# A change to a kernel

A Trainium2 kernel in Tile. Each change is traced through the code before it is run; then its result is given, and at the end why.

## The inputs

From the reference program:

~~~python
D_MODEL = 1024
BATCH = 1
SEQ = 256
DEPTH = 2
HEAD_DIM = 64
N_HEADS = D_MODEL // HEAD_DIM
MIX_WIDTH = N_HEADS * HEAD_DIM
N_MIXERS = 3
Q_BLOCK = 128
ROPE_THETA = 10000.0
EPS = 1e-6
NEG_INF = -1e30
BIG = 1e30
SCALE = HEAD_DIM ** -0.5
NSA_KV_HEADS = 4
NSA_CMP_LEN = 32
NSA_CMP_STRIDE = 16
NSA_SLC_LEN = 64
NSA_TOPK = 16
NSA_WINDOW = 512
NSA_Q_BLOCK = 64
A_IN = MIX_WIDTH + 6 * NSA_KV_HEADS * HEAD_DIM + 3 * N_HEADS + MIX_WIDTH
SWA_KV_HEADS = 2
SWA_WINDOW = 128
B_IN = MIX_WIDTH + 2 * SWA_KV_HEADS * HEAD_DIM + MIX_WIDTH
C_IN = 3 * MIX_WIDTH + N_HEADS + MIX_WIDTH
kernel_name = 'hybrid_nsa_swasink_fox_trunk'
_drawn_inputs = setup_inputs
def setup_inputs(seed: int = 0) -> dict:
    key = jax.random.key(seed)
    keys = iter(jax.random.split(key, 32))
    n_a, n_b, n_c = layer_counts()
    def nrm(shape, scale):
        return scale * jax.random.normal(next(keys), shape, jnp.float32)
    def gain(shape):
        return 1.0 + nrm(shape, 0.02)
    cmp_flat = NSA_CMP_LEN * HEAD_DIM
    return {
        'x': nrm((BATCH, SEQ, D_MODEL), 1.0),
        'positions': jnp.broadcast_to(jnp.arange(SEQ, dtype=jnp.int32), (BATCH, SEQ)),
        'norm_gains': gain((DEPTH, D_MODEL)),
        'a_w_in': nrm((n_a, D_MODEL, A_IN), D_MODEL ** -0.5),
        'a_q_gain': gain((n_a, HEAD_DIM)),
        'a_k_gain': gain((n_a, 3, HEAD_DIM)),
        'a_cmp_pos': nrm((n_a, 2, NSA_CMP_LEN, HEAD_DIM), 0.1),
        'a_cmp_w1': nrm((n_a, 2, cmp_flat, HEAD_DIM), cmp_flat ** -0.5),
        'a_cmp_w2': nrm((n_a, 2, HEAD_DIM, HEAD_DIM), HEAD_DIM ** -0.5),
        'a_w_out': nrm((n_a, MIX_WIDTH, D_MODEL), MIX_WIDTH ** -0.5),
        'b_w_in': nrm((n_b, D_MODEL, B_IN), D_MODEL ** -0.5),
        'b_q_gain': gain((n_b, HEAD_DIM)),
        'b_k_gain': gain((n_b, HEAD_DIM)),
        'b_sinks': nrm((n_b, N_HEADS), 0.5),
        'b_w_out': nrm((n_b, MIX_WIDTH, D_MODEL), MIX_WIDTH ** -0.5),
        'c_w_in': nrm((n_c, D_MODEL, C_IN), D_MODEL ** -0.5),
        'c_forget_bias': 4.0 + nrm((n_c, N_HEADS), 0.5),
        'c_q_gain': gain((n_c, HEAD_DIM)),
        'c_k_gain': gain((n_c, HEAD_DIM)),
        'c_w_out': nrm((n_c, MIX_WIDTH, D_MODEL), MIX_WIDTH ** -0.5),
    }
def setup_inputs(seed=0):
    import zlib
    import numpy as np
    out = dict(_drawn_inputs(seed))
    spreads = {}
    factors = {'norm_gains': 7.527,
     'a_q_gain': 8.0,
     'a_k_gain': 8.0,
     'a_cmp_pos': 4.287,
     'b_q_gain': 8.0,
     'b_k_gain': 8.0,
     'b_sinks': 62.347}
    for name, (base, spread) in spreads.items():
        noise = np.random.default_rng([zlib.crc32(name.encode()), seed]).standard_normal(out[name].shape)
        drawn = base * np.exp(spread * noise) if base else spread * noise
        out[name] = jnp.asarray(drawn.astype(out[name].dtype))
    for name, factor in factors.items():
        out[name] = (out[name] * factor).astype(out[name].dtype)
    return out
~~~

## The kernel

This version passes the check below.

~~~python
from contextlib import ExitStack
import numpy as np
import concourse.bass as bass
import concourse.tile as tile
from concourse import mybir
from concourse.masks import make_identity
from concourse._compat import with_exitstack
F32 = mybir.dt.float32
F32R = mybir.dt.float32r
BF = mybir.dt.bfloat16
I32 = mybir.dt.int32
AF = mybir.ActivationFunctionType
ALU = mybir.AluOpType
AX = mybir.AxisListType
PSUM = bass.MemoryType.PSUM
T = 256
D = 1024
HD = 64
NH = 16
EPS = 1e-6
NEG = -1e30
HP, HPZ, HPS, HPT, HPQ, HPF = 200, 200, 0, 100, 0, 0
RSC, QLO = 'p', 'd'
WPS = ('d', 'd', 'd', 'd', 'd', 'd', 'd', 'd', 'd')
PHASES = (4, 13, 23, 29, 37, 43, 49, 55)
PSC0 = 'dp'
PSC1 = 'pp'
PSL = 'pppd'
SQE = 'aaaa'
RSK, KLO = 'p', 'dp'
OZH, QHI, KHI = 'a', 'a', 'a'
KTM = 'pd'
ZE = 'dp'
OZL, RTE, SSE = 'd', 'p', 'd'
NQS, NW1, NWARM, NRAW, NWHL, NP, NPT = 2, 4, 13, 5, 5, 11, 3
TWO_PI_1 = 6.28125
TWO_PI_2 = float((np.float32(2 * np.pi - 6.28125).view(np.int32) & np.int32(-4096)).view(np.float32))
TWO_PI_3 = float(np.float32(2 * np.pi - 6.28125 - TWO_PI_2))
INV_2PI = float(np.float32(1.0 / (2 * np.pi)))
MAGIC = 12582912.0
PI_LOW = 3.1415925
class Pool:
    def __init__(self, eng):
        self.eng = eng
    def tensor_tensor(self, out, a, b, op):
        self.eng.tensor_tensor(out, a, b, op=op)
    def tensor_scalar(self, out, a, s0, s1, op0, op1=None):
        if op1 is None:
            s1, op1 = 1.0, ALU.mult
        self.eng.tensor_scalar(out, a, s0, s1, op0=op0, op1=op1)
    def memset(self, out, value):
        self.eng.memset(out, value)
    def tensor_copy(self, out, a):
        self.eng.tensor_scalar(out, a, 1.0, 1.0, op0=ALU.mult, op1=ALU.mult)
def swap_halves(ap, n):
    p, h, d = ap.ap
    return bass.AP(tensor=ap.tensor, offset=ap.offset + 32, ap=[list(p), list(h), [-32, 2], [1, 32]])
def halves(ap):
    return ap.rearrange("p n (a b) -> p n a b", a=2)
@with_exitstack
def tile_hybrid_trunk(ctx: ExitStack, tc: tile.TileContext, x, positions, norm_gains, a_w_in, a_cmp_pos,
                      a_cmp_w2, a_w_out, b_w_in, b_w_out, small, cmp_w1, out):
    nc = tc.nc
    pool = Pool(nc.gpsimd)
    ENG = {'d': nc.vector, 'p': pool}
    xd = x[0]
    outd = out[0]
    awi, awo, bwi, bwo = a_w_in[0], a_w_out[0], b_w_in[0], b_w_out[0]
    const = ctx.enter_context(tc.tile_pool(name="const", bufs=1))
    wpool = ctx.enter_context(tc.tile_pool(name="wpool", bufs=NWHL))
    work = ctx.enter_context(tc.tile_pool(name="work", bufs=2))
    ps_s = ctx.enter_context(tc.tile_pool(name="ps_s", bufs=2, space=PSUM))
    ps_t = ctx.enter_context(tc.tile_pool(name="ps_t", bufs=2, space=PSUM))
    ps_a = ctx.enter_context(tc.tile_pool(name="ps_a", bufs=1, space=PSUM))
    def bank(name, tag="s"):
        return ps_s.tile([128, 512], F32, name=name, tag=tag)
    def banks(name, tag="acc"):
        return [bank(f"{name}{h}", tag) for h in range(2)]
    def mm(o, l, r, start, stop):
        nc.tensor.matmul(o, lhsT=l, rhs=r, start=start, stop=stop)
    warm = work.tile([128, 256], BF, name="warm", tag="sq", bufs=1)
    nc.gpsimd.memset(warm, 0.0)
    def warm_up(n):
        pw = bank("pw", "acc")
        for i in range(n):
            mm(pw[:, 0:256], warm[:, 0:128], warm, True, True)
    def load_x(name):
        xt = work.tile([128, 2, D], F32, name=name, tag="big", bufs=1)
        for h in range(2):
            nc.sync.dma_start(xt[:, h], xd[h * 128:(h + 1) * 128, :])
        return [xt[:, h] for h in range(2)]
    nload, NLOW = [0], 4
    npt = [0]
    WHS = ('aap', 'a', 'aad', 'aad', 'a', 'a', 'a', 'a', 'a')
    PTE = 'a'
    def copy_to(eng, dst, src):
        if eng == 'a':
            nc.scalar.activation(dst, src, AF.Copy)
        else:
            ENG[eng].tensor_copy(dst, src)
    def load_raw(w, k0, nk, c0, n, step=None):
        raw = wpool.tile([128, nk, n], F32, name="wraw", tag="wraw", bufs=NRAW)
        for k in range(0, nk, step or nk):
            ks = slice((k0 + k) * 128, (k0 + k + (step or nk)) * 128)
            nc.sync.dma_start(raw[:, k:k + (step or nk)], w[ks, c0:c0 + n].rearrange("(k p) n -> p k n", p=128))
        return raw
    def split_w(raw, step=None):
        wh = wpool.tile(list(raw.shape), F32R, name="wh", tag="wh")
        wl = wpool.tile(list(raw.shape), F32R, name="wl", tag="wl")
        with tc.high_priority(offset=HP if nload[0] >= NLOW else 0):
            hp_ = WHS[sum(nload[0] >= n for n in PHASES)]
            for k in range(0, raw.shape[1], step or raw.shape[1]):
                ks = slice(k, k + (step or raw.shape[1]))
                copy_to(hp_[nload[0] % len(hp_)], wh[:, ks], raw[:, ks])
            pat = WPS[sum(nload[0] >= n for n in PHASES)]
            eng = pat[nload[0] % len(pat)]
            nload[0] += 1
            cut = {'d': raw.shape[1], 'p': 0, 'b': raw.shape[1] // 2}[eng]
            cuts = [(nc.vector, slice(0, cut)), (pool, slice(cut, raw.shape[1]))]
            if step:
                cuts = [((nc.vector, pool)[k >= cut], slice(k, k + 1)) for k in range(raw.shape[1])]
            for e_, ks in cuts:
                if ks.stop > ks.start:
                    e_.tensor_tensor(wl[:, ks], raw[:, ks], wh[:, ks].bitcast(F32), op=ALU.subtract)
        return wh, wl
    def load_w(w, k0, nk, c0, n):
        return split_w(load_raw(w, k0, nk, c0, n))
    xt0 = work.tile([128, 2, D], F32, name="x", tag="big", bufs=1)
    xh = [xt0[:, h] for h in range(2)]
    grows = work.tile([16, 128], F32, name="grows", tag="rt2")
    posi = const.tile([128, 2], I32, name="posi")
    sm = work.tile([128, 432], F32, name="sm", tag="zt", bufs=1)
    first_w = []
    FK = 1
    def early(c):
        if c in "abcd":
            h, n = "abcd".index(c) // 2, "abcd".index(c) % 2
            nc.sync.dma_start(xh[h][:, 512 * n:512 * n + 512], xd[128 * h:128 * h + 128, 512 * n:512 * n + 512])
        elif c == "g":
            nc.sync.dma_start(grows, norm_gains.rearrange("l (k p) -> (l k) p", p=128))
        elif c == "p":
            nc.sync.dma_start(posi, positions.rearrange("o (h p) -> p (o h)", p=128))
        elif c == "m":
            nc.sync.dma_start(sm, bass.AP(tensor=small.tensor, offset=small.offset, ap=[[0, 128], [1, 432]]))
        else:
            n = len(first_w)
            first_w.append(load_raw(awi, 2 * n, 2, 1024, 512, 1 if n < FK else None))
    for c in 'acgwbdmpww':
        early(c)
    warm_up(NWARM)
    ident0 = work.tile([128, 128], F32, name="ident0", tag="rt1")
    make_identity(nc, ident0)
    identr = const.tile([128, 128], F32R, name="identr")
    nc.vector.tensor_copy(identr, ident0)
    ident = identr.bitcast(F32)
    gT = const.tile([128, 16], F32, name="gT")
    pg = ps_t.tile([128, 16], F32, name="pg", tag="pt")
    nc.tensor.transpose(pg, grows, ident[0:16, 0:16])
    nc.vector.tensor_copy(gT, pg)
    mask = const.tile([128, 512], F32, name="mask")
    cmask = const.tile([128, 2, 16], F32, name="cmask")
    valid = const.tile([128, 1], F32, name="valid")
    hmask = const.tile([64, 4], F32, name="hmask")
    def make_masks():
        nc.gpsimd.memset(mask, 0.0)
        nc.gpsimd.memset(cmask, 0.0)
        for c in (128, 384):
            nc.gpsimd.affine_select(out=mask[:, c:c + 128], in_=mask[:, c:c + 128], pattern=[[-1, 128]],
                                    compare_op=ALU.is_ge, fill=NEG, base=0, channel_multiplier=1)
        nc.gpsimd.affine_select(out=mask[:, 0:128], in_=mask[:, 0:128], pattern=[[1, 128]], compare_op=ALU.is_gt, fill=NEG,
                                base=0, channel_multiplier=-1)
        nc.gpsimd.affine_select(out=cmask, in_=cmask, pattern=[[128, 2], [-16, 16]], compare_op=ALU.is_ge, fill=NEG,
                                base=-31, channel_multiplier=1)
        nc.gpsimd.memset(valid, 1.0)
        nc.gpsimd.affine_select(out=valid, in_=valid, pattern=[[0, 1]], compare_op=ALU.is_ge, fill=0.0, base=-31,
                                channel_multiplier=1)
        nc.gpsimd.memset(hmask, 0.5)
        nc.gpsimd.affine_select(out=hmask, in_=hmask, pattern=[[-16, 4]], compare_op=ALU.is_ge, fill=0.0, base=0,
                                channel_multiplier=1)
        nc.gpsimd.affine_select(out=hmask, in_=hmask, pattern=[[16, 4]], compare_op=ALU.is_ge, fill=0.0, base=15,
                                channel_multiplier=-1)
    halfpi = const.tile([128, 1], F32, name="halfpi")
    nc.gpsimd.memset(halfpi, float(np.pi / 2))
    mhalf = const.tile([128, 1], F32, name="mhalf")
    nc.gpsimd.memset(mhalf, -0.5)
    def rsqrt(dst, src, a, b):
        shape = list(src.shape)
        m = work.tile(shape, F32, name="rs_m", tag="rs_m")
        y = work.tile(shape, F32, name="rs_y", tag="rs_y")
        t = work.tile(shape, F32, name="rs_t", tag="rs_t")
        nc.vector.tensor_scalar(m, src, a, b, op0=ALU.mult, op1=ALU.add)
        nc.vector.tensor_scalar(t.bitcast(I32), m.bitcast(I32), 1, None, op0=ALU.logical_shift_right)
        nc.vector.tensor_scalar(y.bitcast(I32), t.bitcast(I32), -1.0, 1597463007.0, op0=ALU.mult, op1=ALU.add)
        for i in range(3):
            nc.vector.tensor_tensor(t, y, y, op=ALU.mult)
            nc.vector.scalar_tensor_tensor(t, t, -0.5, m, op0=ALU.mult, op1=ALU.mult)
            nc.vector.scalar_tensor_tensor(dst if i == 2 else y, t, 1.5, y, op0=ALU.add, op1=ALU.mult)
    def row_rsqrt(dst, s0, s1, a):
        ss = work.tile(list(dst.shape), F32, name="rs_h", tag="rs_h")
        nc.vector.tensor_tensor(ss, s0, s1, op=ALU.add)
        rsqrt(dst, ss, a, EPS)
    def split(hi, lo, src, first, second):
        copy_to(first, hi, src)
        ENG[second].tensor_tensor(lo, src, hi.bitcast(F32), op=ALU.subtract)
    GE = 'ad'
    def norm_transpose(xt, layer, hT, h, ns=(0, 1)):
        for n in ns:
            pt = ps_t.tile([128, 4, 128], F32, name="ptn", tag="pt")
            for k in range(4):
                nc.tensor.transpose(pt[:, k], xt[:, (4 * n + k) * 128:(4 * n + k + 1) * 128], ident)
            for k in range(4):
                kk = 4 * n + k
                gk = gT[:, 8 * layer + kk:8 * layer + kk + 1]
                hi = hT[:, 0, kk, h * 128:(h + 1) * 128]
                if GE[kk % len(GE)] == 'a':
                    nc.scalar.activation(hi, pt[:, k], AF.Copy, scale=gk)
                else:
                    nc.vector.tensor_scalar(hi, pt[:, k], gk, None, op0=ALU.mult)
                nc.vector.scalar_tensor_tensor(hT[:, 1, kk, h * 128:(h + 1) * 128], pt[:, k], gk, hi.bitcast(F32),
                                               op0=ALU.mult, op1=ALU.subtract)
    def spread(r):
        rows = work.tile([128, T], F32, name="rrows", tag="rrows", bufs=1)
        ones = work.tile([128, 128], F32, name="ones", tag="rt2")
        nc.vector.memset(ones, 1.0)
        pr = ps_t.tile([128, T], F32, name="pr", tag="pt")
        for h in range(2):
            dg = work.tile([128, 128], F32, name="dg", tag="rt1")
            nc.vector.tensor_scalar(dg, ident, r[:, h:h + 1], None, op0=ALU.mult)
            mm(pr[:, h * 128:(h + 1) * 128], ones, dg, True, True)
        nc.scalar.activation(rows, pr, AF.Copy)
        return rows
    def proj(acc, hT, h, w, nk, k0):
        wh, wl = w
        for k in range(nk):
            hh = hT[:, 0, k0 + k, h * 128:(h + 1) * 128]
            hl = hT[:, 1, k0 + k, h * 128:(h + 1) * 128]
            for i, (s, m) in enumerate(((hh, wh), (hh, wl), (hl, wh))):
                mm(acc, s, m[:, k, :], k0 + k == 0 and i == 0, k0 + k == 7 and i == 2)
    def sumsq(dst, ps, n, r):
        sq = work.tile([128, n, HD], F32, name="sq", tag="sq", bufs=1)
        nc.scalar.activation(sq, ps, AF.Square, scale=r)
        ENG[SSE].tensor_reduce(dst, sq, axis=AX.X, op=ALU.add)
    def rope_terms(ps, n, h, tab, eng='d'):
        t1 = work.tile([128, n, HD], F32, name="rt1", tag="rt1")
        t2 = work.tile([128, n, HD], F32, name="rt2", tag="rt2")
        if tab is None:
            c = trig0[:, h, 2, None, None, :].to_broadcast([128, n, 2, 32])
            s = trig0[:, h, None, 0:2, :].to_broadcast([128, n, 2, 32])
        else:
            c = halves(tabc[:, h, tab:tab + 1]).to_broadcast([128, n, 2, 32])
            s = halves(tabs[:, h, tab:tab + 1]).to_broadcast([128, n, 2, 32])
        nc.vector.tensor_tensor(halves(t1), halves(ps), c, op=ALU.mult)
        ENG[eng].tensor_tensor(halves(t2), swap_halves(ps, n), s, op=ALU.mult)
        return t1, t2
    def dup(ap, n):
        return ap[:, :, None, :].to_broadcast([128, n, 2, HD])
    def heads(ap):
        return ap.rearrange("p (n d) -> p n d", d=HD)
    def q_prep(pss, tab, qTs, h0, rf, nrq):
        ssq = work.tile([128, 2, 8], F32, name="qssq", tag="qssq")
        ts = [rope_terms(pss[h], 8, h, tab, 'd') for h in range(2)]
        for h in range(2):
            sumsq(ssq[:, h], pss[h], 8, rf[:, h:h + 1])
        for h in range(2):
            t1, t2 = ts[h]
            ENG[RTE].tensor_tensor(t1, t1, t2, op=ALU.add)
            qs = work.tile([128, 8, 2, HD], F32R, name="qs", tag="qs", bufs=NQS)
            split(qs[:, :, 0, :], qs[:, :, 1, :], t1, QHI, QLO)
            for b in range(2):
                pt = ps_t.tile([128, 4, 128], F32R, name="ptq", tag="pt")
                for i in range(4):
                    nc.tensor.transpose(pt[:, i], qs[:, 4 * b + i].rearrange("p a d -> p (a d)"), identr)
                nc.scalar.activation(qTs[h][:, h0 + 4 * b:h0 + 4 * b + 4, :], pt, AF.Copy)
        root = work.tile([128, 2, 8], F32, name="qr", tag="qr")
        pool.tensor_scalar(ssq, ssq, 1.0, HD * EPS, op0=ALU.mult, op1=ALU.add)
        pool.tensor_tensor(root, ssq, mhalf[:, :, None].to_broadcast([128, 2, 8]), op=ALU.pow)
        pool.tensor_scalar(nrq[:, :, h0:h0 + 8], root, -1.0, 1.0, op0=ALU.mult, op1=ALU.mult)
    def k_prep(pss, ng, tab, kt, c0, rf):
        ssq = work.tile([128, 2, ng], F32, name="kssq", tag="kssq")
        r = work.tile([128, 2, ng], F32, name="kr", tag="kr")
        for h in range(2):
            sumsq(ssq[:, h], pss[h], ng, rf[:, h:h + 1])
        ts = [rope_terms(pss[h], ng, h, tab, 'd') for h in range(2)]
        rsqrt(r, ssq, 1.0 / HD, EPS)
        for h in range(2):
            t1, t2 = ts[h]
            ENG[RTE].tensor_tensor(t1, t1, t2, op=ALU.add)
            ENG[RSK].tensor_tensor(t1, t1, r[:, h, :, None].to_broadcast([128, ng, HD]), op=ALU.mult)
            kp = work.tile([128, 2, ng, 2, HD], F32R, name="kp", tag="qs", bufs=NQS)
            for part in range(2):
                ks = kp[:, part]
                if part == 0:
                    if KHI == 'a':
                        nc.scalar.activation(ks, dup(t1, ng), AF.Copy)
                    else:
                        for a in range(2):
                            ENG[KHI].tensor_copy(ks[:, :, a], t1)
                else:
                    for a in range(2):
                        ENG[KLO[a]].tensor_tensor(ks[:, :, a], t1, kp[:, 0, :, a].bitcast(F32), op=ALU.subtract)
                pt = ps_t.tile([128, ng, 128], F32R, name="ptk", tag="pt")
                for g in range(ng):
                    nc.tensor.transpose(pt[:, g], ks[:, g].rearrange("p a d -> p (a d)"), identr)
                nc.scalar.activation(kt[:, part, :, c0[h]:c0[h] + 128], pt, AF.Copy)
    def z_gate(hT, wd, c0, zt, g, rows):
        pz = ps_a.tile([128, 2, T], F32, name="pz", tag="pz")
        for c in range(2):
            w = load_w(wd, 0, 8, c0 + 128 * (2 * g + c), 128)
            for k in range(8):
                sh, sl = w[0][:, k, :], w[1][:, k, :]
                for i, (s, m) in enumerate(((sh, hT[:, 0, k]), (sh, hT[:, 1, k]), (sl, hT[:, 0, k]))):
                    mm(pz[:, c], s, m, c == 0 and k == 0 and i == 0, c == 1 and k == 7 and i == 2)
        th = work.tile([128, 2, T], F32, name="zth", tag="zth", bufs=1)
        with tc.high_priority(offset=HPZ):
            zg = zt[:, 2 * g:2 * g + 2, :]
            nc.vector.tensor_tensor(zg, pz, rows[:, None, :].to_broadcast([128, 2, T]), op=ALU.mult)
            nc.scalar.activation(th, zg, AF.Tanh, scale=0.5)
            if ZE[g % len(ZE)] == 'd':
                nc.vector.scalar_tensor_tensor(zg, th, 1.0, zg, op0=ALU.add, op1=ALU.mult)
            else:
                nc.gpsimd.tensor_scalar(th, th, 1.0, 1.0, op0=ALU.add, op1=ALU.mult)
                nc.gpsimd.tensor_tensor(zg, th, zg, op=ALU.mult)
    def blocks2(ap):
        return ap.rearrange("p (b t) -> p b t", b=2)
    def scores(p, s, mk, nr, floor, nm, total):
        nc.vector.tensor_tensor_reduce(out=p, in0=s, in1=mk, scale=nr, scalar=floor, op0=ALU.add, op1=ALU.min,
                                       accum_out=nm)
        nc.scalar.activation(p, p, AF.Exp, scale=-1.0, bias=nm, accum_out=total)
    def finish_unit(po, zt, h, g4, oz):
        if g4 == 3 and h == 1 and 1:
            zs = zt[:, 6:8, 128:256]
            hi, lo = oz[:, 0, 6:8, :], oz[:, 1, 6:8, :]
            of = work.tile([128, 2, 128], F32, name="of", tag="of")
            nc.vector.scalar_tensor_tensor(hi, po, 0.5, zs, op0=ALU.mult, op1=ALU.mult)
            nc.vector.scalar_tensor_tensor(of, po, 0.5, zs, op0=ALU.mult, op1=ALU.mult)
            nc.vector.tensor_tensor(lo, of, hi.bitcast(F32), op=ALU.subtract)
            return
        of = work.tile([128, 2, 128], F32, name="of", tag="of")
        nc.vector.scalar_tensor_tensor(of, po, 0.5, zt[:, 2 * g4:2 * g4 + 2, h * 128:(h + 1) * 128], op0=ALU.mult,
                                       op1=ALU.mult)
        split(oz[:, 0, 2 * g4:2 * g4 + 2, :], oz[:, 1, 2 * g4:2 * g4 + 2, :], of, OZH, OZL)
    def pv(po, blocks, first):
        for i, (v, ptb) in enumerate(blocks):
            pr = ptb.rearrange("p (a b) t -> p a b t", b=2)
            for par in range(2):
                mm(po[64 * par:64 * par + 64], v, pr[:, :, par, :], first and i == 0, i == len(blocks) - 1)
    def transpose_p(srcs):
        pt = ps_t.tile([128, 4, 128], F32, name="ptp", tag="pt")
        for i, s in enumerate(srcs):
            nc.tensor.transpose(pt[:, i], s, ident)
        sb = work.tile([128, 4, 128], F32, name="ptsb", tag="ptsb", bufs=NPT)
        with tc.high_priority(offset=HPT):
            copy_to(PTE[npt[0] % len(PTE)], sb, pt)
            npt[0] += 1
        return sb
    def out_proj(oz, w, xt, sq_out, last):
        ws = {}
        pys = [banks("pya", "acc"), banks("pyb", "s")]
        acc = [[pys[n][h] for n in range(2)] for h in range(2)]
        KM = 3
        if last:
            tail = ps_a.tile([128, 256], F32, name="tail", tag="pz")
        order = [(kk, n, h) for n in range(2) for kk in range(KM) for h in range(2)]
        order += [(kk, n, h) for h in range(2) for n in range(2) for kk in range(KM, 4)]
        for kk, n, h in order:
            if (kk, n) not in ws:
                ws[kk, n] = load_w(w, 2 * kk, 2, 512 * n, 512)
            wh, wl = ws[kk, n]
            for k in range(2):
                sh, sl = oz[h][:, 0, 2 * kk + k, :], oz[h][:, 1, 2 * kk + k, :]
                if last and h == 1 and n == 1:
                    continue
                for i, (s, m) in enumerate(((sh, wh), (sh, wl), (sl, wh))):
                    mm(acc[h][n], s, m[:, k, :], kk == 0 and k == 0 and i == 0, kk == 3 and k == 1 and i == 2)
            if last and h == 1 and n == 1:
                for q in range(2):
                    for k in range(2):
                        sh, sl = oz[h][:, 0, 2 * kk + k, :], oz[h][:, 1, 2 * kk + k, :]
                        for i, (s, m) in enumerate(((sh, wh), (sh, wl), (sl, wh))):
                            mm(tail if q else acc[h][n][:, 0:256], s, m[:, k, 256 * q:256 * q + 256],
                               kk == 0 and k == 0 and i == 0, kk == 3 and k == 1 and i == 2)
            if kk == 3:
                sl_ = slice(512 * n, 512 * (n + 1))
                if last:
                    for c0, c1, src in (((512, 768, acc[h][n][:, 0:256]), (768, 1024, tail)) if h == 1 and n == 1
                                        else ((512 * n, 512 * n + 512, acc[h][n]),)):
                        nc.vector.tensor_tensor(xt[h][:, c0:c1], src, xt[h][:, c0:c1], op=ALU.add)
                        nc.sync.dma_start(outd[h * 128:(h + 1) * 128, c0:c1], xt[h][:, c0:c1])
                else:
                    nc.vector.tensor_tensor(xt[h][:, sl_], acc[h][n], xt[h][:, sl_], op=ALU.add)
                    sq = work.tile([128, 512], F32, name="xsq", tag="sq", bufs=1)
                    nc.scalar.activation(sq, xt[h][:, sl_], AF.Square, accum_out=sq_out[:, n, h:h + 1])
    hT = work.tile([128, 2, 8, T], F32R, name="hT", tag="hT", bufs=1)
    r0 = const.tile([128, 2], F32, name="r0")
    r0h = const.tile([128, 2], F32, name="r0h")
    r1 = const.tile([128, 2], F32, name="r1")
    nrq0 = const.tile([128, 2, NH], F32, name="nrq0")
    nrq1 = const.tile([128, 2, NH], F32, name="nrq1")
    with tc.high_priority(offset=1000):
        for n in range(2):
            for h in range(2):
                norm_transpose(xh[h], 0, hT, h, (n,))
    def row_factors():
        sq = work.tile([128, 2, D], F32, name="x2", tag="oz")
        s2 = work.tile([128, 4], F32, name="ss2", tag="sqs")
        for h in range(2):
            for n in range(2):
                xs, so = xh[h][:, 512 * n:512 * n + 512], s2[:, 2 * h + n:2 * h + n + 1]
                if SQE[2 * h + n] == 'a':
                    nc.scalar.activation(sq[:, h, 512 * n:512 * n + 512], xs, AF.Square, accum_out=so)
                else:
                    nc.vector.tensor_tensor_reduce(out=sq[:, h, 512 * n:512 * n + 512], in0=xs, in1=xs, scale=1.0,
                                                   scalar=0.0, op0=ALU.mult, op1=ALU.add, accum_out=so)
        row_rsqrt(r0, s2[:, 0:4:2], s2[:, 1:4:2], 1.0 / D)
        nc.vector.tensor_scalar(r0h, r0, 0.5, None, op0=ALU.mult)
    rows0 = []
    sinks = const.tile([128, NH], F32, name="sinks")
    kgain0 = const.tile([64, HD], F32, name="kgain0")
    posf = const.tile([128, 2], F32, name="posf")
    trig0 = const.tile([128, 2, 3, 32], F32, name="trig0")
    tabc = const.tile([128, 2, 6, HD], F32, name="tabc")
    tabs = const.tile([128, 2, 6, HD], F32, name="tabs")
    nsink = const.tile([128, NH], F32, name="nsink")
    def rope_tables(cp):
        trig = cp.tile([128, 2, 3, 32], F32, name="trig")
        gains = sm[:, 0:384].rearrange("p (g d) -> p g d", d=HD)
        inv_freq = sm[:, 384:416]
        eng = ENG['p']
        nc.vector.tensor_copy(posf, posi)
        ang = work.tile([128, 2, 32], F32, name="ang", tag="rt1")
        for h in range(2):
            eng.tensor_scalar(ang[:, h], inv_freq, posf[:, h:h + 1], None, op0=ALU.mult)
        kf = work.tile([128, 2, 32], F32, name="kf", tag="rt2")
        tm = work.tile([128, 2, 32], F32, name="tm", tag="rt1")
        eng.tensor_scalar(kf, ang, INV_2PI, MAGIC, op0=ALU.mult, op1=ALU.add)
        eng.tensor_scalar(kf, kf, -MAGIC, None, op0=ALU.add)
        for c in (TWO_PI_1, TWO_PI_2, TWO_PI_3):
            eng.tensor_scalar(tm, kf, -c, None, op0=ALU.mult)
            eng.tensor_tensor(ang, tm, ang, op=ALU.add)
        eng.tensor_scalar(ang, ang, PI_LOW, -PI_LOW, op0=ALU.min, op1=ALU.max)
        aba = work.tile([128, 2, 32], F32, name="aba", tag="rt2")
        nc.scalar.activation(trig[:, :, 1, :], ang, AF.Sin)
        nc.vector.scalar_tensor_tensor(aba, ang, -1.0, ang, op0=ALU.mult, op1=ALU.max)
        nc.scalar.activation(trig[:, :, 2, :], aba, AF.Sin, bias=halfpi, scale=-1.0)
        eng.tensor_scalar(trig[:, :, 0, :], trig[:, :, 1, :], -1.0, None, op0=ALU.mult)
        for h in range(2):
            nc.vector.tensor_scalar(trig0[:, h], trig[:, h], r0[:, h:h + 1], None, op0=ALU.mult)
        for lo, hi, tr in ((0, 4, trig0), (4, 6, trig)):
            for h in range(2):
                nc.gpsimd.tensor_tensor(halves(tabc[:, h, lo:hi]), halves(gains[:, lo:hi]),
                                        tr[:, h, 2, None, None, :].to_broadcast([128, hi - lo, 2, 32]), op=ALU.mult)
                nc.gpsimd.tensor_tensor(halves(tabs[:, h, lo:hi]), swap_halves(gains[:, lo:hi], hi - lo),
                                        tr[:, h, None, 0:2, :].to_broadcast([128, hi - lo, 2, 32]), op=ALU.mult)
        pool.tensor_copy(sinks, sm[:, 416:432])
        pool.tensor_scalar(nsink, sm[:, 416:432], -1.0, None, op0=ALU.mult)
        pool.tensor_copy(kgain0, sm[0:64, 64:128])
    kt = work.tile([128, 2, 4, 528], F32R, name="kt", tag="big", bufs=1)
    vv = const.tile([128, 2, 2, 4, HD], F32, name="vv", tag="vv")
    gate = const.tile([128, 2, 3, NH], F32, name="gate")
    vbd = const.tile([64, 4, 4, HD], F32, name="vbd", tag="vbd")
    K_SLC, K_WIN = (144, 0), (272, 400)
    qTs = [work.tile([128, NH, 128], F32R, name=f"qT{h}", tag="qT") for h in range(2)]
    def queries(n):
        acc = banks("aq")
        for kk in range(4):
            w = load_w(awi, 2 * kk, 2, 512 * n, 512)
            for h in range(2):
                proj(acc[h], hT, h, w, 2, 2 * kk)
        q_prep([heads(acc[h]) for h in range(2)], 0, qTs, 8 * n, r0, nrq0)
    with tc.tile_pool(name="cmp", bufs=1) as cp:
        w2 = cp.tile([128, HD], F32, name="w2")
        posr = cp.tile([16, 2, 128], F32, name="posr", tag="hr")
        ktv = [cp.tile([128, 5, 272], F32, name=f"ktv{i}") for i in range(2)]
        for i in range(2):
            ENG[KTM[i]].memset(ktv[i], 0.0)
        acc = banks("akc")
        for kk in range(4):
            w = split_w(first_w[kk], 1 if kk < FK else None) if kk < len(first_w) else load_w(awi, 6, 2, 1024, 512)
            for h in range(2):
                proj(acc[h], hT, h, w, 2, 2 * kk)
        for c in 'mrt':
            {'r': row_factors, 't': lambda: rope_tables(cp), 'm': make_masks, 's': lambda: rows0.append(spread(r0))}[c]()
        nc.sync.dma_start(w2, a_cmp_w2[0].rearrange("i e d -> (i e) d"))
        nc.sync.dma_start(posr, a_cmp_pos[0].rearrange("i (j a) d -> j i (a d)", a=2))
        for i in range(2):
            pp = ps_t.tile([128, 16], F32, name="pp", tag="pt")
            nc.tensor.transpose(pp, posr[:, i], ident[0:16, 0:16])
            nc.vector.tensor_copy(ktv[i][:, 4, 0:32:2], pp)
        for h in range(2):
            kd = cp.tile([128, 2, 4, 2, HD], F32, name="kd", tag="kd", bufs=1)
            kc = acc[h][:, 0:256].rearrange("p (g d) -> p g d", d=HD)
            vc = acc[h][:, 256:512].rearrange("p (g d) -> p g d", d=HD)
            t1, t2 = rope_terms(kc, 4, h, None, 'd')
            for a in range(2):
                pool.tensor_tensor(kd[:, 0, :, a, :], t1, t2, op=ALU.add)
            nc.scalar.activation(kd[:, 1], dup(vc, 4), AF.Copy, scale=r0[:, h:h + 1])
            for i in range(2):
                pt = ps_t.tile([128, 4, 128], F32, name="ptc", tag="pt")
                for g in range(4):
                    nc.tensor.transpose(pt[:, g], kd[:, i, g].rearrange("p a d -> p (a d)"), ident)
                nc.scalar.activation(ktv[i][0:64, 0:4, 128 * h:128 * h + 128], pt[0:64], AF.Copy)
                s = 1 - h
                nc.scalar.activation(ktv[i][64:128, 0:4, 128 * h + s - 1:128 * h + 127], pt[64:128, :, s:128],
                                     AF.Copy)
        w1 = []
        def load_w1():
            w1.append(work.tile([128, 2, 16, HD], F32, name="w1", tag="zt", bufs=1))
            nc.sync.dma_start(w1[0], cmp_w1)
        def keys_selected():
            acc = banks("aks", "s")
            for kk in range(4):
                w = load_w(awi, 2 * kk, 2, 1536, 512)
                for h in range(2):
                    proj(acc[h], hT, h, w, 2, 2 * kk)
            k_prep([heads(acc[h][:, 0:256]) for h in range(2)], 4, 2, kt, K_SLC, r0)
            for h in range(2):
                nc.scalar.activation(vv[:, 0, h], acc[h][:, 256:512].rearrange("p (g d) -> p g d", d=HD), AF.Copy,
                                     scale=r0[:, h:h + 1])
        def keys_window():
            acck = banks("akw")
            for k0 in (0, 4):
                w = load_w(awi, k0, 4, 2048, 256)
                for h in range(2):
                    proj(acck[h][:, 0:256], hT, h, w, 4, k0)
            accv = banks("avw", "s")
            for k0, nk in ((0, 3), (3, 3), (6, 2)):
                w = load_w(awi, k0, nk, 2304, 304)
                for h in range(2):
                    proj(accv[h][:, 0:304], hT, h, w, nk, k0)
            k_prep([heads(acck[h][:, 0:256]) for h in range(2)], 4, 3, kt, K_WIN, r0)
            for h in range(2):
                nc.scalar.activation(vv[:, 1, h], accv[h][:, 0:256].rearrange("p (g d) -> p g d", d=HD), AF.Copy,
                                     scale=r0[:, h:h + 1])
                gt = work.tile([128, 48], F32, name="gt", tag="gt", bufs=1)
                nc.scalar.activation(gt, accv[h][:, 256:304], AF.Tanh, scale=r0h[:, h:h + 1])
                nc.vector.tensor_scalar(gate[:, h].rearrange("p a b -> p (a b)"), gt, 0.5, 0.5, op0=ALU.mult, op1=ALU.add)
            nc.vector.tensor_scalar(gate[:, 0, 0, :], gate[:, 0, 0, :], valid, None, op0=ALU.mult)
        def compress():
            ph = bank("ph")[:, 0:80].rearrange("p (g c) -> p g c", c=16)
            for j in range(16):
                for i in range(2):
                    mm(ph[64 * i:64 * i + 64], w1[0][:, i, j, :], ktv[i][:, :, 2 * j:2 * j + 241:16], j == 0, j == 15)
            hb = cp.tile([128, 1], F32, name="hb")
            nc.vector.tensor_copy(hb, ph[:, 4, 0:1])
            hx = cp.tile([128, 4, 16], F32, name="hx")
            nc.vector.tensor_scalar(hx, ph[:, 0:4, :], hb, None, op0=ALU.add)
            hs = cp.tile([128, 4, 16], F32, name="hs")
            nc.vector.tensor_tensor(hs, hx, hx, op=ALU.mult)
            nc.vector.tensor_scalar(hs, hs, 0.044715, 1.0, op0=ALU.mult, op1=ALU.add)
            nc.vector.tensor_tensor(hs, hs, hx, op=ALU.mult)
            nc.scalar.activation(hs, hs, AF.Tanh, scale=float(np.sqrt(2.0 / np.pi)))
            nc.vector.scalar_tensor_tensor(hx, hs, 1.0, hx, op0=ALU.add, op1=ALU.mult)
            pk = bank("pk")[0:64, 0:HD]
            mm(pk, hx[0:64].rearrange("p g c -> p (g c)"), w2[0:64], True, True)
            kcm = cp.tile([64, HD], F32, name="kcm")
            kcs = cp.tile([64, HD], F32, name="kcs")
            ssq = cp.tile([64, 1], F32, name="cssq")
            r = cp.tile([64, 1], F32, name="cr")
            nc.scalar.activation(kcm, pk, AF.Copy, scale=0.5)
            nc.scalar.activation(kcs, kcm, AF.Square, accum_out=ssq)
            rsqrt(r, ssq, 1.0 / HD, EPS)
            nc.vector.scalar_tensor_tensor(kcm, kcm, r, kgain0, op0=ALU.mult, op1=ALU.mult)
            kp = cp.tile([64, 2, 2, HD], F32R, name="kp", tag="hr")
            kdup = kcm[:, None, :].to_broadcast([64, 2, HD])
            nc.vector.tensor_copy(kp[:, 0], kdup)
            nc.vector.tensor_tensor(kp[:, 1], kdup, kp[:, 0].bitcast(F32), op=ALU.subtract)
            pt = ps_t.tile([128, 2, 64], F32R, name="ptkc", tag="pt")
            for part in range(2):
                nc.tensor.transpose(pt[:, part], kp[:, part].rearrange("p a d -> p (a d)"), identr[0:64, 0:64])
            for part in range(2):
                nc.vector.tensor_copy(kt[:, part, :, 128:144], pt[:, part].rearrange("p (g c) -> p g c", c=16))
            hr = cp.tile([128, 4, 4, 16], F32, name="hr", tag="kd")
            nc.vector.tensor_copy(hr[64:128], hx[64:128, :, None, :].to_broadcast([64, 4, 4, 16]))
            pvc = bank("pvc")[0:64, 0:256].rearrange("p (g d) -> p g d", d=HD)
            for g in range(4):
                mm(pvc[:, g], hr[64:128, g].rearrange("p a b -> p (a b)"), w2[64:128], True, True)
            for a in range(4):
                nc.vector.tensor_scalar(vbd[:, :, a, :], pvc, hmask[:, a:a + 1], None, op0=ALU.mult)
        if not rows0:
            rows0.append(spread(r0))
        load_w1()
        for step in 'wsn':
            {'s': keys_selected, 'w': keys_window, 'n': compress, 'q': lambda: queries(0)}[step]()
    att = ctx.enter_context(tc.tile_pool(name="att", bufs=2))
    zt = work.tile([128, 8, T], F32, name="zt", tag="zt", bufs=1)
    ozs = [work.tile([128, 2, 8, 128], F32R, name=f"oz{h}", tag="oz") for h in range(2)]
    def zs0(g):
        z_gate(hT, awi, 2608, zt, g, rows0[0])
    def attend0(g):
        for h in range(2):
            qT, oz = qTs[h], ozs[h]
            nb = h + 1
            nm = att.tile([128, 4, 2], F32, name="nm", tag="nm", bufs=4)
            sums = att.tile([128, 4, 3], F32, name="sums", tag="sums", bufs=4)
            cs = att.tile([128, 4, 16], F32, name="cs", tag="cs")
            ps = []
            for i in range(4):
                hd = 4 * g + i
                nr = nrq0[:, h, hd:hd + 1]
                p = att.tile([128, 2, nb, 128], F32, name="p", tag="p", bufs=NP)
                ps.append(p)
                if h == 0:
                    s = bank("s0")
                    for part in range(2):
                        mm(s[:, 0:272], qT[:, hd, :], kt[:, part, g, 128:400], part == 0, part == 1)
                    nc.vector.scalar_tensor_tensor(cs[:, i, :], s[:, 0:16], nr, cmask[:, 0], op0=ALU.mult,
                                                   op1=ALU.subtract)
                    svs = [s[:, 16:144], s[:, 144:272]]
                    mks = [mask[:, 128:256]] * 2
                else:
                    svs, mks = [], [blocks2(mask[:, 128:384]), blocks2(mask[:, 256:512])]
                    for m in range(2):
                        s = bank(f"s{m + 1}")
                        w = (272, 256)[m]
                        for part in range(2):
                            mm(s[:, 0:w], qT[:, hd, :], kt[:, part, g, 272 * m:272 * m + w], part == 0, part == 1)
                        svs.append(s[:, 0:288].rearrange("p (b t) -> p b t", b=2)[:, :, 0:128] if m == 0
                                   else blocks2(s[:, 0:256]))
                        if m == 0:
                            nc.vector.scalar_tensor_tensor(cs[:, i, :], s[:, 128:144], nr, cmask[:, 1], op0=ALU.mult,
                                                           op1=ALU.subtract)
                for m in range(2):
                    pm = p[:, m, 0] if h == 0 else p[:, m]
                    scores(pm, svs[m], mks[m], nr, 3e38, nm[:, i, m:m + 1], sums[:, i, m + 1:m + 2])
            cm = att.tile([128, 4], F32, name="cm", tag="cm")
            nc.vector.tensor_reduce(cm, cs, axis=AX.X, op=ALU.min)
            nc.vector.tensor_tensor(cs, cs, cm[:, :, None].to_broadcast([128, 4, 16]), op=ALU.subtract)
            nc.scalar.activation(cs, cs, AF.Exp, scale=-1.0)
            nc.vector.tensor_reduce(sums[:, :, 0], cs, axis=AX.X, op=ALU.add)
            rg = att.tile([128, 4, 3], F32, name="rg", tag="rg")
            nc.vector.reciprocal(rg, sums)
            nc.vector.tensor_tensor(rg, rg, gate[:, h, :, 4 * g:4 * g + 4].rearrange("p m i -> p i m"), op=ALU.mult)
            nc.vector.tensor_tensor(cs, cs, rg[:, :, 0:1].to_broadcast([128, 4, 16]), op=ALU.mult)
            for i in range(4):
                for m in range(2):
                    pm = ps[i][:, m].rearrange("p b t -> p (b t)")
                    ENG[(PSC0, PSC1)[h][m]].tensor_scalar(pm, pm, rg[:, i, m + 1:m + 2], None, op0=ALU.mult)
            ptc = ps_t.tile([64, 128], F32, name="ptcs", tag="pt")
            nc.tensor.transpose(ptc, cs.rearrange("p a b -> p (a b)"), ident)
            pcs = att.tile([64, 128], F32, name="pcs", tag="pcs")
            nc.vector.tensor_copy(pcs, ptc)
            po = ps_a.tile([128, 2, 128], F32, name="po", tag="pa")
            for pr in range(2):
                mm(po[:, pr], vbd[:, g, :, :].rearrange("p a d -> p (a d)")[:, 128 * pr:128 * pr + 128], pcs,
                   pr == 0, False)
            blocks = []
            for m in range(2):
                for b in range(nb):
                    kb = (b, 1 - b)[m == 0] if h == 1 else 0
                    blocks.append((vv[:, m, kb, g, :], transpose_p([ps[i][:, m, b] for i in range(4)])))
            pv(po, blocks, False)
            finish_unit(po, zt, h, g, oz)
    for step in 'q0 z0 q1 a0 z1 a1 z2 a2 z3 a3'.split():
        {'q': queries, 'z': zs0, 'a': attend0}[step[0]](int(step[1:]))
    sqs = work.tile([128, 2, 2], F32, name="sqs1", tag="sqs")
    xh = load_x("x1")
    out_proj(ozs, awo, xh, sqs, False)
    hT = work.tile([128, 2, 8, T], F32R, name="hT1", tag="hT", bufs=1)
    with tc.high_priority(offset=200):
        for h in range(2):
            norm_transpose(xh[h], 1, hT, h)
    row_rsqrt(r1, sqs[:, 0], sqs[:, 1], 1.0 / D)
    for h in range(2):
        for tb in (tabc, tabs):
            pool.tensor_scalar(tb[:, h, 4:6], tb[:, h, 4:6], r1[:, h:h + 1], None, op0=ALU.mult)
    rows1 = spread(r1)
    kt1 = const.tile([128, 2, 2, T], F32R, name="kt1", tag="vbd")
    v1 = const.tile([128, 2, 2, HD], F32, name="v1", tag="vv")
    qTs = [work.tile([128, NH, 128], F32R, name=f"qTb{h}", tag="qT") for h in range(2)]
    def queries1(n):
        acc = banks("aqb")
        order = [(kk, h) for h in range(2) for kk in range(4)] if n == 0 else [(kk, h) for kk in range(4) for h in range(2)]
        ws = {}
        for kk, h in order:
            if kk not in ws:
                ws[kk] = load_w(bwi, 2 * kk, 2, 512 * n, 512)
            proj(acc[h], hT, h, ws[kk], 2, 2 * kk)
        q_prep([heads(acc[h]) for h in range(2)], 4, qTs, 8 * n, r1, nrq1)
    def keys1():
        acc = banks("akv1", "s")
        wk = [load_w(bwi, k0, 4, 1024, 256) for k0 in (0, 4)]
        for kk in range(2):
            for h in range(2):
                proj(acc[h][:, 0:256], hT, h, wk[kk], 4, 4 * kk)
        k_prep([heads(acc[h][:, 0:128]) for h in range(2)], 2, 5, kt1, (0, 128), r1)
        for h in range(2):
            nc.scalar.activation(v1[:, h], heads(acc[h][:, 128:256]), AF.Copy, scale=r1[:, h:h + 1])
    zt = work.tile([128, 8, T], F32, name="zt1", tag="zt", bufs=1)
    ozs = [work.tile([128, 2, 8, 128], F32R, name=f"ozb{h}", tag="oz") for h in range(2)]
    def zs1(u):
        z_gate(hT, bwi, 1280, zt, u, rows1)
    def attend1(u):
        for h in range(2):
            qT, oz = qTs[h], ozs[h]
            nb = h + 1
            g = u // 2
            nm = att.tile([128, 4], F32, name="nm1", tag="nm", bufs=4)
            sums = att.tile([128, 4], F32, name="sums1", tag="sums", bufs=4)
            es = att.tile([128, 4], F32, name="es", tag="es")
            ps = []
            per = 4 // nb
            for a in range(nb):
                s = bank("sb")
                sv = s.rearrange("p (c k) -> p c k", k=128 * nb)
                for i in range(per):
                    j = per * a + i
                    for part in range(2):
                        mm(sv[:, i], qT[:, 4 * u + j, :], kt1[:, part, g, 0:128 * nb], i == 0 and part == 0,
                           i == per - 1 and part == 1)
                for i in range(per):
                    j = per * a + i
                    p = att.tile([128, nb, 128], F32, name="pb", tag="p", bufs=NP)
                    scores(p.rearrange("p b t -> p (b t)"), sv[:, i], mask[:, 128:256] if h == 0 else mask[:, 0:256],
                           nrq1[:, h, 4 * u + j:4 * u + j + 1], nsink[:, 4 * u + j:4 * u + j + 1], nm[:, j:j + 1], sums[:, j:j + 1])
                    ps.append(p)
            nc.vector.tensor_tensor(es, sinks[:, 4 * u:4 * u + 4], nm, op=ALU.add)
            nc.scalar.activation(es, es, AF.Exp)
            rg = att.tile([128, 4], F32, name="rg1", tag="rg")
            nc.vector.tensor_tensor(rg, sums, es, op=ALU.add)
            nc.vector.reciprocal(rg, rg)
            for i in range(4):
                pm = ps[i].rearrange("p b t -> p (b t)")
                ENG[PSL[i]].tensor_scalar(pm, pm, rg[:, i:i + 1], None, op0=ALU.mult)
            po = ps_a.tile([128, 2, 128], F32, name="po1", tag="pa")
            pv(po, [(v1[:, b, g, :], transpose_p([ps[i][:, b] for i in range(4)])) for b in range(nb)], True)
            finish_unit(po, zt, h, u, oz)
    for step in 'q0 k0 z0 a0 q1 z1 a1 z2 a2 z3 a3'.split():
        {'q': queries1, 'k': lambda n: keys1(), 'z': zs1, 'a': attend1}[step[0]](int(step[1:]))
    out_proj(ozs, bwo, xh, None, True)
_INS = ['x', 'positions', 'norm_gains', 'a_w_in', 'a_cmp_pos', 'a_cmp_w2', 'a_w_out', 'b_w_in', 'b_w_out']
def kernel(**inputs):
    import numpy as _np
    import concourse.bacc as _bacc
    import concourse.tile as _tile
    from concourse import mybir as _mybir
    from concourse.bass_utils import run_bass_kernel_spmd as _run
    f32 = _np.float32
    g = _np.concatenate([_np.asarray(inputs['a_q_gain']), _np.asarray(inputs['a_k_gain'])[0],
                         _np.asarray(inputs['b_q_gain']), _np.asarray(inputs['b_k_gain'])], axis=0)
    inv_freq = (10000.0 ** (-_np.arange(32, dtype=_np.float64) * 2.0 / 64)).astype(f32)
    small = _np.concatenate([g.reshape(-1), inv_freq, _np.asarray(inputs['b_sinks']).reshape(-1)])[None]
    cmp_w1 = _np.asarray(inputs['a_cmp_w1'])[0].reshape(2, 16, 128, HD).transpose(2, 0, 1, 3)
    laid = {'small': small, 'cmp_w1': cmp_w1}
    nc = _bacc.Bacc("TRN2", target_bir_lowering=False, num_devices=1)
    arrays, args = {}, []
    for name in _INS + list(laid):
        a = _np.ascontiguousarray(laid[name] if name in laid else inputs[name])
        arrays[f"in_{name}_dram"] = a
        args.append(nc.dram_tensor(f"in_{name}_dram", a.shape, _mybir.dt.from_np(a.dtype), kind="ExternalInput").ap())
    out = nc.dram_tensor("out_0_dram", (1, T, D), F32, kind="ExternalOutput").ap()
    with _tile.TileContext(nc, schedule_with_timeline_sim=True) as tc:
        tile_hybrid_trunk(tc, *args, out)
    r = _run(nc, [arrays], core_ids=[0])
    return r.results[0]["out_0_dram"]
~~~

## The check

Each version is built for the chip and then run in the instruction-level simulator with its race detector on. The run must end, and the outputs must be finite and agree with the reference within bounds. A version can fail by a data race, a semaphore race, a deadlock, NaN or inf, wrong values, a read of memory that it has not written, or a refusal by the build. The simulator fills memory that was never written with NaN and refuses most reads of bytes that still belong to an earlier tile. Tile gives a tile its slot at its first write; tiles of one tag take their slots in the order in which the code first writes them, while other ready work may be reordered; a deadlock over slots is found when the kernel is built.

## Change 1, to the kernel above

~~~diff
--- before.py
+++ after.py
@@ -339,11 +339,11 @@
         nc.vector.scalar_tensor_tensor(of, po, 0.5, zt[:, 2 * g4:2 * g4 + 2, h * 128:(h + 1) * 128], op0=ALU.mult,
                                        op1=ALU.mult)
         split(oz[:, 0, 2 * g4:2 * g4 + 2, :], oz[:, 1, 2 * g4:2 * g4 + 2, :], of, OZH, OZL)
-    def pv(po, blocks, first):
-        for i, (v, ptb) in enumerate(blocks):
+    def pv(po, blocks, last):
+        for i, (v, ptb) in enumerate(reversed(blocks)):
             pr = ptb.rearrange("p (a b) t -> p a b t", b=2)
             for par in range(2):
-                mm(po[64 * par:64 * par + 64], v, pr[:, :, par, :], first and i == 0, i == len(blocks) - 1)
+                mm(po[64 * par:64 * par + 64], v, pr[:, :, par, :], i == 0, last and i == len(blocks) - 1)
     def transpose_p(srcs):
         pt = ps_t.tile([128, 4, 128], F32, name="ptp", tag="pt")
         for i, s in enumerate(srcs):
@@ -457,7 +457,11 @@
     kt = work.tile([128, 2, 4, 528], F32R, name="kt", tag="big", bufs=1)
     vv = const.tile([128, 2, 2, 4, HD], F32, name="vv", tag="vv")
     gate = const.tile([128, 2, 3, NH], F32, name="gate")
-    vbd = const.tile([64, 4, 4, HD], F32, name="vbd", tag="vbd")
+    vbd = const.tile([128, 4, 4, HD], F32, name="vbd", tag="vbd")
+    nc.gpsimd.memset(vbd[64:128], 0.0)
+    cwide = [const.tile([128, 8, 16], F32, name=f"cwide{i}") for i in range(2)]
+    for i in range(2):
+        nc.gpsimd.memset(cwide[i], 0.0)
     K_SLC, K_WIN = (144, 0), (272, 400)
     qTs = [work.tile([128, NH, 128], F32R, name=f"qT{h}", tag="qT") for h in range(2)]
     def queries(n):
@@ -575,7 +579,7 @@
             for g in range(4):
                 mm(pvc[:, g], hr[64:128, g].rearrange("p a b -> p (a b)"), w2[64:128], True, True)
             for a in range(4):
-                nc.vector.tensor_scalar(vbd[:, :, a, :], pvc, hmask[:, a:a + 1], None, op0=ALU.mult)
+                nc.vector.tensor_scalar(vbd[0:64, :, a, :], pvc, hmask[:, a:a + 1], None, op0=ALU.mult)
         if not rows0:
             rows0.append(spread(r0))
         load_w1()
@@ -592,7 +596,8 @@
             nb = h + 1
             nm = att.tile([128, 4, 2], F32, name="nm", tag="nm", bufs=4)
             sums = att.tile([128, 4, 3], F32, name="sums", tag="sums", bufs=4)
-            cs = att.tile([128, 4, 16], F32, name="cs", tag="cs")
+            cw = cwide[h]
+            cs = cw[:, 0:4]
             ps = []
             for i in range(4):
                 hd = 4 * g + i
@@ -635,20 +640,20 @@
                 for m in range(2):
                     pm = ps[i][:, m].rearrange("p b t -> p (b t)")
                     ENG[(PSC0, PSC1)[h][m]].tensor_scalar(pm, pm, rg[:, i, m + 1:m + 2], None, op0=ALU.mult)
-            ptc = ps_t.tile([64, 128], F32, name="ptcs", tag="pt")
-            nc.tensor.transpose(ptc, cs.rearrange("p a b -> p (a b)"), ident)
-            pcs = att.tile([64, 128], F32, name="pcs", tag="pcs")
+            ptc = ps_t.tile([128, 128], F32, name="ptcs", tag="pt")
+            nc.tensor.transpose(ptc, cw.rearrange("p a b -> p (a b)"), ident)
+            pcs = att.tile([128, 128], F32, name="pcs", tag="pcs")
             nc.vector.tensor_copy(pcs, ptc)
             po = ps_a.tile([128, 2, 128], F32, name="po", tag="pa")
-            for pr in range(2):
-                mm(po[:, pr], vbd[:, g, :, :].rearrange("p a d -> p (a d)")[:, 128 * pr:128 * pr + 128], pcs,
-                   pr == 0, False)
             blocks = []
             for m in range(2):
                 for b in range(nb):
                     kb = (b, 1 - b)[m == 0] if h == 1 else 0
                     blocks.append((vv[:, m, kb, g, :], transpose_p([ps[i][:, m, b] for i in range(4)])))
             pv(po, blocks, False)
+            for pr in range(2):
+                mm(po[:, pr], vbd[:, g, :, :].rearrange("p a d -> p (a d)")[:, 128 * pr:128 * pr + 128], pcs,
+                   False, pr == 1)
             finish_unit(po, zt, h, g, oz)
     for step in 'q0 z0 q1 a0 z1 a1 z2 a2 z3 a3'.split():
         {'q': queries, 'z': zs0, 'a': attend0}[step[0]](int(step[1:]))
~~~

### Trace

1. The hunks in order.
   - `pv`: the third parameter changes from `first` to `last`. The blocks are walked with `reversed(blocks)`, start is `i == 0`, and stop is `last and i == len(blocks) - 1`. It touches `po` (ps_a, tag "pa", one bank) and the `ptsb` tiles (work, `bufs=NPT`).
   - `vbd` grows from 64 to 128 partitions, with a gpsimd memset of the upper 64. Two const tiles `cwide0` and `cwide1` of [128, 8, 16] F32 appear, zeroed on gpsimd.
   - `compress` writes `vbd[0:64, :, a, :]`.
   - `attend0`: `cs` becomes a view `cw[:, 0:4]` of `cwide[h]`.
   - The transpose takes all of `cw`; `ptc` and `pcs` become [128, 128]; the two `vbd` matmuls move after `pv` with flags `False, pr == 1`.

2. Accumulation flags in `attend0`. `pv(po, blocks, False)` now starts at i = 0. For par 0 the output is `po[0:64]` and for par 1 it is `po[64:128]`, each 2 x 128 = 256 columns. Does the second start clear the first group's bits? The Trainium skill's PSUM page puts the clear at bank x written 32-partition quadrants. Partitions 0-63 and 64-127 lie in different quadrants, so the starts stay apart. After them all 256 columns on all four quadrants have their bits set.

3. The moved `vbd` matmuls write `po[:, 0]` and `po[:, 1]`, columns 0-127 and 128-255, over 128 partitions with start False. Both find set bits and add. Stop is raised only at pr = 1; the same page gives the last flag no effect on the data. The sum holds the same terms as before, and `finish_unit` reads `po` afterwards.

4. `attend1` calls `pv(po, [...], True)`. With nb = 1, i = 0 is both start and stop. With nb = 2, i = 0 starts and i = 1 stops. Both are complete groups, and `reversed` receives a list, which it accepts.

5. The widened operands. `cw` rearranged is [128, 128]; its transpose against `ident` [128, 128] gives [128, 128], 512 B per partition in one bank. `ptc` rows 64-127 are the transposed zero columns from `nc.gpsimd.memset(cwide[i], 0.0)`. The `vbd` slice for a g is [128, 128]: rows 0-63 come from `compress`, rows 64-127 from `nc.gpsimd.memset(vbd[64:128], 0.0)`. The product on those rows is 0 x 0. Is any of it NaN? Both memsets cover every byte that the 64-row writes leave, so no.

6. Space and tags. `vbd` keeps 4 x 4 x 64 x 4 = 4096 B per partition, and `kt1` on the same tag has 2 x 2 x 256 x 4 = 4096 B. The cwide tiles add 2 x 512 = 1024 B, while the "cs" tag of two 256 B slots goes. The growth is small. The names `cwide0` and `cwide1` differ, as `ktv0` and `ktv1` do in a one-buffer pool where both stay live.

7. Reuse of `cwide[h]` across g. At g = 1 the `scalar_tensor_tensor` into `cs[:, i, :]` overwrites bytes that the g = 0 transpose read. That is a write after read within one tile, which Tile tracks and orders. Columns 64-127 are never rewritten. This costs overlap only.

8. Slots of `ptsb` against the new order. `transpose_p` allocates `sb` with `tag="ptsb", bufs=NPT`, and the constants line `NQS, NW1, NWARM, NRAW, NWHL, NP, NPT = 2, 4, 13, 5, 5, 11, 3` gives NPT = 3. In `attend0` all `transpose_p` calls are traced before `pv`, so every `sb` is written in the order of `blocks`.
   - h = 0: nb = 1, so 2 m x 1 b = 2 tiles, B0 and B1. Three slots hold both. `pv` runs B1, B0. No shortage.
   - h = 1: nb = 2, so 4 tiles B0, B1, B2, B3. At best B0, B1 and B2 take all three slots, and the copy into B3 needs one of them released.

9. Who releases B0, B1 or B2 for h = 1? Their only readers are `mm(po[...], v, pr[:, :, par, :], ...)` in `pv`. In the new order those are traced as B3 (i = 0, start), B2, B1, B0. Every par-0 matmul writes the same bytes `po[0:64]`, and every par-1 matmul the same `po[64:128]`. Tile tracks write-after-write per access, so B2's matmul depends on B3's, B1's on B2's and B0's on B1's.

10. Can the scheduler move a matmul to break this? Reordering is open to ready work only. B2's matmul is not ready until B3's has been issued. B3's matmul reads the B3 tile, whose first write is the ACT copy `copy_to(PTE[...], sb, pt)`. That copy waits for a slot, the slot waits for the release of B0, and the release waits for B0's matmul, last in the chain. The cycle is: copy B3 -> release B0 -> mm B0 -> mm B1 -> mm B2 -> mm B3 -> copy B3. B1 and B2 as the freed slot close the same cycle. `tc.high_priority(offset=HPT)` alters priority, not dependencies.

11. Did the forward order have this cycle? There mm B0 came first after the `vbd` matmuls, needing only B0 and `pcs`. It could issue before the copy of B3 and release slot 0, so three slots sufficed for four tiles. The reversal removes exactly that exit.

12. The `pt` slots in PSUM (bufs 2) do not rescue it: the transposes into `pt` for B2 and B3 can issue once the copies of B0 and B1 are done, but B3's `pt` is then stuck behind its copy. `attend1` has at most two blocks and would fit.

13. Weighing. Flags, zero padding, shapes and space all close. The remaining fault lies in `attend0(0)` at h = 1: four `ptsb` tiles needed by an accumulation that consumes the fourth first, with three slots. It holds on every schedule and would be met while the kernel is being built, before any value is computed. The forecast is a deadlock over slots.

Verdict before the run: it deadlocks (chance of passing: 3 in 100).

### Result

The version deadlocked.

~~~text
DeadlockException: Deadlock detected!
Tile x1_2170 (needed by I-2171, InstDMACopy from kernel.py::90) is waiting for a slot of tag 'big' of pool 'work' (bufs=1); all of that tag's slots are held by kt_191.
Tile ptsb_1362 (needed by I-1363, InstActivation from kernel.py::98) is waiting for a slot of tag 'ptsb' (without tag= or offset=, a tile's tag is its name) of pool 'work' (bufs=3); all of that tag's slots are held by ptsb_1341, ptsb_1348, ptsb_1355.
Tile ptp_1511 (needed by I-1512, InstMatmult from kernel.py::350) is waiting for a slot of tag 'pt' of pool 'ps_t' (bufs=2); all of that tag's slots are held by ptp_1357, ptp_1504.
Tile wh_2269 (needed by I-2271, InstActivation from kernel.py::98) is waiting for a slot of tag 'wh' (without tag= or offset=, a tile's tag is its name) of pool 'wpool' (bufs=5); all of that tag's slots are held by wh_2179, wh_2197, wh_2215, wh_2233, wh_2251.
Tile p_1736 (needed by I-1741, InstCustomDveAnt from kernel.py::326) is waiting for a slot of tag 'p' (without tag= or offset=, a tile's tag is its name) of pool 'att' (bufs=11); all of that tag's slots are held by p_1446, p_1455, p_1464, p_1473, p_1530, p_1542, p_1554, p_1566, p_1709, p_1718, p_1727.
Tile s2_1798 (needed by I-1799, InstMatmult from kernel.py::80) is waiting for a slot of tag 's' of pool 'ps_s' (bufs=2); all of that tag's slots are held by s0_1737, s1_1794.
Tile wraw_2451 (needed by I-2452, InstDMACopy from kernel.py::105) is waiting for a slot of tag 'wraw' (without tag= or offset=, a tile's tag is its name) of pool 'wpool' (bufs=5); all of that tag's slots are held by wraw_2267, wraw_2285, wraw_2300, wraw_2427, wraw_2439.
If the tiles on a line above must be live at the same time, raise bufs= for their tag or give some of them another tag.
  line 756, in kernel: with _tile.TileContext(nc, schedule_with_timeline_sim=True) as tc:
~~~

## Trying a fix

Steps 8 to 10 found this: ptsb_1362 waits on tag 'ptsb' (bufs=3), held by ptsb_1341, ptsb_1348 and ptsb_1355. Building blocks in accumulation order supplies the missing release. Raising NPT instead costs 2048 B of nearly full SBUF.

~~~diff
--- before.py
+++ after.py
@@ -341,5 +341,5 @@
         split(oz[:, 0, 2 * g4:2 * g4 + 2, :], oz[:, 1, 2 * g4:2 * g4 + 2, :], of, OZH, OZL)
     def pv(po, blocks, last):
-        for i, (v, ptb) in enumerate(reversed(blocks)):
+        for i, (v, ptb) in enumerate(blocks):
             pr = ptb.rearrange("p (a b) t -> p a b t", b=2)
             for par in range(2):
@@ -647,6 +647,6 @@
             po = ps_a.tile([128, 2, 128], F32, name="po", tag="pa")
             blocks = []
-            for m in range(2):
-                for b in range(nb):
+            for m in reversed(range(2)):
+                for b in reversed(range(nb)):
                     kb = (b, 1 - b)[m == 0] if h == 1 else 0
                     blocks.append((vv[:, m, kb, g, :], transpose_p([ps[i][:, m, b] for i in range(4)])))
@@ -728,5 +728,5 @@
                 ENG[PSL[i]].tensor_scalar(pm, pm, rg[:, i:i + 1], None, op0=ALU.mult)
             po = ps_a.tile([128, 2, 128], F32, name="po1", tag="pa")
-            pv(po, [(v1[:, b, g, :], transpose_p([ps[i][:, b] for i in range(4)])) for b in range(nb)], True)
+            pv(po, [(v1[:, b, g, :], transpose_p([ps[i][:, b] for i in reversed(range(4))][::-1])) for b in reversed(range(nb))], True)
             finish_unit(po, zt, h, u, oz)
     for step in 'q0 k0 z0 a0 q1 z1 a1 z2 a2 z3 a3'.split():
~~~

The first tile written is now the first one read, so its matmuls release a slot for the fourth copy, and the sums keep the order that the change gave them. No space is added: SBUF counts to about 210,850 B of roughly 212,990 B per partition. The other waits in the message should follow from this cycle. What remains is a hidden fault in the widened operands or in the late `vbd` accumulation, whose flags appear sound. Chance of passing: 90 in 100.

The patched version passed the check.

The run confirms that three `ptsb` slots suffice once the blocks are written in the order in which `pv` reads them; the patched version was not run on a chip. The patch cures the fault. It keeps the reversed sum by moving the reversal out of `pv`. In `attend1`, `reversed(range(4))` with `[::-1]` yields the same list and does nothing. No run tested the hunks singly, and the SBUF total in the forecast stays unconfirmed.

## Why change 1 failed

The deciding rule is Tile's slot allocation: by the check, tiles of one tag are first written in the order of the code, and, as the message shows, a new tile waits while every slot of its tag is held. A group that reads its last-written tile first therefore needs all its tiles live at once. Before the change the first-written tile was also the first read, so its matmuls could run and release a slot for the fourth.

On a chip. The build stops while the instructions are being ordered, so no program exists and nothing reaches a chip.

The trace in hindsight. The forecast was right, and steps 8 to 10 decided it.

Step 11 says that forward mm B0 came "needing only B0 and `pcs`". That is too narrow: it also reads its `vv` slice, and the `vbd` matmuls before it read `vbd`. None of these waits for B3, so the comparison stands.

The patched version passes with the moved `vbd` matmuls, the start flag `i == 0` and the zeroed `cwide` tiles unchanged. That settles the doubts of steps 2 to 7 for the simulator.

To carry over. When a change reverses the order in which an accumulation into one PSUM tile reads rotating buffers, count the tiles written before the first one read can be released; if the last-written tile is read first, the tag needs a slot for every tile of the group. Raise its `bufs`, give some of the tiles another tag, or write the tiles in the order in which they are read, as here.
